# A change to a kernel

A Trainium2 kernel in Tile. Each change is traced through the code before it is run; then its result is given, and at the end why.

## The inputs

From the reference program:

~~~python
D_MODEL = 1024
BATCH = 1
SEQ = 512
DEPTH = 1
N_ATTN_HEADS = 8
SUB_HEAD_DIM = 64
V_HEAD_DIM = 2 * SUB_HEAD_DIM
ATTN_WIDTH = N_ATTN_HEADS * V_HEAD_DIM
ROPE_THETA = 10000.0
Q_BLOCK = 128
LAMBDA_BASE = 0.8
LAMBDA_AMP = 0.6
LAMBDA_RATE = 0.3
LRU_WIDTH = 1024
LRU_BLOCKS = 8
LRU_BLOCK_DIM = LRU_WIDTH // LRU_BLOCKS
CONV_WIDTH = 4
CONV_PAD_LEFT = (CONV_WIDTH - 1) // 2
CONV_PAD_RIGHT = CONV_WIDTH - 1 - CONV_PAD_LEFT
LRU_C = 8.0
N_DIRECTIONS = 2
N_GATED_BRANCHES = 2
PROJ_WIDTH = 3 * ATTN_WIDTH + 2 * LRU_WIDTH + N_GATED_BRANCHES * D_MODEL
SPLIT_POINTS = (ATTN_WIDTH, 2 * ATTN_WIDTH, 3 * ATTN_WIDTH,
                3 * ATTN_WIDTH + LRU_WIDTH, 3 * ATTN_WIDTH + 2 * LRU_WIDTH)
N_GROUPS = 4
EXPERTS_PER_GROUP = 4
N_EXPERTS = N_GROUPS * EXPERTS_PER_GROUP
TOP_K_IN_GROUP = 2
EXPERT_HIDDEN = 512
TOKEN_BLOCK = 128
RMS_EPS = 1e-6
kernel_name = "hybrid_diffattn_rglru_hmoe_encoder"
~~~

The reference program's inputs, by name, type and shape:

~~~text
x: float32 [1, 512, 1024]
norm1_gain: float32 [1, 1024]
w_in: float32 [1, 1024, 7168]
b_gates: float32 [1, 2048]
q_norm_gain: float32 [1, 64]
k_norm_gain: float32 [1, 64]
lambda_q1: float32 [1, 64]
lambda_k1: float32 [1, 64]
lambda_q2: float32 [1, 64]
lambda_k2: float32 [1, 64]
attn_subln_gain: float32 [1, 128]
w_attn_o: float32 [1, 1024, 1024]
conv_w: float32 [1, 4, 1024]
conv_b: float32 [1, 1024]
lru_wa: float32 [1, 2, 8, 128, 128]
lru_ba: float32 [1, 2, 1024]
lru_wi: float32 [1, 2, 8, 128, 128]
lru_bi: float32 [1, 2, 1024]
lru_lambda: float32 [1, 2, 1024]
w_lru_o: float32 [1, 1024, 1024]
w_out: float32 [1, 1024, 1024]
norm2_gain: float32 [1, 1024]
w_group_router: float32 [1, 1024, 4]
b_group_router: float32 [1, 4]
w_expert_router: float32 [1, 1024, 16]
b_expert_router: float32 [1, 16]
w_expert_gate: float32 [1, 16, 1024, 512]
w_expert_up: float32 [1, 16, 1024, 512]
w_expert_down: float32 [1, 16, 512, 1024]
~~~

## The kernel

This version passes the check below.

~~~python
import math
from contextlib import ExitStack
import numpy as np
import concourse.bass as bass
import concourse.tile as tile
from concourse import bass_utils, mybir
from concourse._compat import with_exitstack
F32 = mybir.dt.float32
F32R = mybir.dt.float32r
BF16 = mybir.dt.bfloat16
U32 = mybir.dt.uint32
I32 = mybir.dt.int32
AF = mybir.ActivationFunctionType
ALU = mybir.AluOpType
AX = mybir.AxisListType
P = 128
D = 1024
S = 512
KD = D // P
NT = S // P
NH = 8
EPS = 1e-6
LAM_INIT = 0.8 - 0.6 * math.exp(-0.3 * 0)
N_EXP = 16
HID = 512
CAP = 104
NR = -(-S // CAP)
RAW = 3
GATES = ((4, 7), (), (4, 7), (1, 3, 5, 7))
RAW1 = 9
HOLD = 4
SOON = 2
EARLY = 1
ONPOOL = ()
P0 = 2
BEHIND = 30
HEAD = 18000
VALUES = 2500
TURN = 1500
LOGITS = 1500
ROWS = S + P
PP = {}
_o = 0
for _n, _w in (("g1", 8), ("convw", 32), ("convb", 8), ("ba", 16), ("bi", 16), ("lam", 16),
               ("bg", 16), ("sub", 1), ("g2c", 8)):
    PP[_n] = (_o, _o + _w)
    _o += _w
NPP = _o
RW = {}
_o = 0
for _n, _w in (("qg", 64), ("kg", 64), ("lq1", 64), ("lk1", 64), ("lq2", 64), ("lk2", 64), ("g2", 1024), ("rb", 20)):
    RW[_n] = (_o, _o + _w)
    _o += _w
NRW = _o
CS = {}
_o = 0
for _n, _w in (("ident", P), ("tok", NT * 4), ("slot", 1), ("nslot", 1), ("beat", 32),
               ("cos", NT * 32), ("sin", NT * 32), ("tri", P), ("iota", P)):
    CS[_n] = (_o, _o + _w)
    _o += _w
NCS = _o
NCS0, NCS1 = CS["cos"][0], CS["tri"][0]
def _constants():
    c = np.zeros((P, NCS), np.float32)
    p = np.arange(P)
    def put(n, v):
        c[:, CS[n][0]:CS[n][1]] = np.asarray(v, np.float32).reshape(P, -1)
    put("ident", np.eye(P))
    put("tri", p[:, None] < p[None, :])
    put("iota", np.broadcast_to(p[None, :] + 1, (P, P)))
    pos = np.arange(S, dtype=np.float32)
    inv = np.float32(10000.0) ** (-np.arange(0, 64, 2, dtype=np.float32) / np.float32(64))
    ang = (pos[:, None] * inv[None, :].astype(np.float32)).astype(np.float32)
    put("cos", np.cos(ang).reshape(NT, P, 32).transpose(1, 0, 2))
    put("sin", np.sin(ang).reshape(NT, P, 32).transpose(1, 0, 2))
    tok = np.zeros((P, NT, 4))
    tok[:, :, 0] = 1.0
    tok[:, :, 1] = p[:, None]
    tok[:, :, 2] = P * np.arange(NT)[None, :]
    put("tok", tok)
    put("slot", S + p)
    put("nslot", -(S + p))
    i, j = np.arange(4)[:, None], np.arange(4)[None, :]
    put("beat", np.broadcast_to(np.concatenate([j < i, j > i], 1).reshape(1, 32), (P, 32)))
    return c
def _bc(ap, axis, n):
    a = ap.unsqueeze(axis)
    shape = list(a.shape)
    shape[axis] = n
    return a.broadcast_to(shape)
@with_exitstack
def hybrid_layer(ctx, tc, x, w_in, w_ao, w_lo, w_out, w_lg, w_rt, w_eg, w_eu, w_ed, pp, rw, cst, out):
    nc = tc.nc
    PE, ACT, DVE, POOL = nc.tensor, nc.scalar, nc.vector, nc.gpsimd
    mm = PE.matmul
    def f(ap):
        return ap.bitcast(F32)
    const = ctx.enter_context(tc.tile_pool(name="const", bufs=1))
    par = ctx.enter_context(tc.tile_pool(name="par", bufs=1))
    keep = ctx.enter_context(tc.tile_pool(name="keep", bufs=1))
    wraw = ctx.enter_context(tc.tile_pool(name="wraw", bufs=RAW))
    wspl = ctx.enter_context(tc.tile_pool(name="wspl", bufs=4))
    psp = ctx.enter_context(tc.tile_pool(name="psp", bufs=1, space=bass.MemoryType.PSUM))
    dram = ctx.enter_context(tc.tile_pool(name="dscr", bufs=1, space=bass.MemoryType.DRAM))
    def pj(name):
        return psp.tile([P, 512], F32, tag="J", name=name, bufs=2)
    def pss(name):
        return psp.tile([P, 512], F32, tag="S", name=name, bufs=3)
    def pm(name, dt=F32):
        return psp.tile([P, 512], dt, tag="M", name=name, bufs=3)
    C = const.tile([P, NCS0], F32, name="cst_sb")
    nc.gpsimd.dma_start(C, cst[:, 0:NCS0])
    PPt = const.tile([P, NPP], F32, name="pp_sb")
    nc.gpsimd.dma_start(PPt, pp)
    NRW1 = RW["g2"][0]
    n1 = tc.alloc_tile_pool(name="n1", bufs=1, side="right")
    R1 = n1.tile([P, NRW1], F32, name="rw_sb")
    nc.gpsimd.dma_start(R1, rw[0:1, 0:NRW1].broadcast_to([P, NRW1]))
    T1 = n1.tile([P, NCS1 - NCS0], F32, name="cst_tab")
    nc.gpsimd.dma_start(T1, cst[:, NCS0:NCS1])
    def cs(n):
        return C[:, CS[n][0]:CS[n][1]]
    def prm(n):
        return PPt[:, PP[n][0]:PP[n][1]]
    def row(n):
        return R1[:, RW[n][0]:RW[n][1]]
    places = {"rope": (keep, 1), "u0": (keep, 1), "u1": (keep, 1), "u2": (keep, 1), "raw": (wraw, RAW)}
    def unit(tag, shape, dt, name):
        pool, n = places[tag]
        return pool.tile(shape, dt, tag=tag, name=name, bufs=n)
    ident = cs("ident")
    mhalf = const.tile([P, 32], F32, name="mhalf")
    POOL.memset(mhalf, -0.5)
    def rpow(dst, src):
        n = src.free_size()
        return POOL.tensor_tensor(dst, src, mhalf[:, :n], op=ALU.pow)
    def split(dst_hi, dst_lo, src, eng=DVE):
        ACT.copy(dst_hi, src)
        eng.tensor_tensor(dst_lo, src, f(dst_hi), op=ALU.subtract)
    def load_split(src, name, behind=()):
        hs, ls_ = [], []
        for i in range(2):
            t = wraw.tile([P, 1024], F32, tag="raw", name=f"{name}_r{i}")
            nc.sync.dma_start(t, src[:, i * 1024:(i + 1) * 1024])
            hi = wspl.tile([P, 1024], F32R, tag="whi", name=f"{name}_h{i}")
            lo = wspl.tile([P, 1024], F32R, tag="wlo", name=f"{name}_l{i}")
            with ExitStack() as order:
                for ins in behind[i:i + 1]:
                    order.enter_context(tc.issue_after(ins))
                split(hi, lo, t)
            hs += [hi[:, q * 256:(q + 1) * 256] for q in range(4)]
            ls_ += [lo[:, q * 256:(q + 1) * 256] for q in range(4)]
        return hs, ls_
    def mm3(ps, wh, wl, ah, al, first=True, last=True):
        mm(ps, wh, ah, start=first, stop=False)
        mm(ps, wh, al, start=False, stop=False)
        return mm(ps, wl, ah, start=False, stop=last)
    hmp = ctx.enter_context(tc.tile_pool(name="hm", bufs=1))
    hT = [hmp.tile([P, KD, S], F32R, tag=f"hm{i}", name=f"hT{i}") for i in range(2)]
    xs = n1.tile([P, NT, D], F32, name="xs")
    for t in range(NT):
        nc.sync.dma_start(xs[:, t], x[t * P:(t + 1) * P])
    st1 = n1.tile([P, 3, NT], F32, name="st1")
    sqj = n1.tile([P, D], F32, name="sqj")
    for t in range(NT):
        ACT.activation(sqj, xs[:, t], AF.Square, accum_out=st1[:, 0, t:t + 1])
        lms = DVE.tensor_scalar(st1[:, 1, t:t + 1], st1[:, 0, t:t + 1], 1.0 / D, EPS, op0=ALU.mult, op1=ALU.add)
        lpw = rpow(st1[:, 2, t:t + 1], st1[:, 1, t:t + 1])
        if t < NT - 2:
            DVE.tensor_scalar(xs[:, t], xs[:, t], st1[:, 2, t:t + 1], None, op0=ALU.mult)
    with tc.issue_after(lms.ins):
        for t in range(NT - 2, NT):
            for c in range(2 if t == NT - 1 else 1):
                sl = slice(c * 512, (c + 1) * 512) if t == NT - 1 else slice(None)
                lsc = DVE.tensor_scalar(xs[:, t, sl], xs[:, t, sl], st1[:, 2, t:t + 1], None, op0=ALU.mult)
    g1 = prm("g1")
    for k in range(KD):
        ps = pm(f"hps{k}")
        for t in range(NT):
            PE.transpose(ps[:, t * P:(t + 1) * P], xs[:, t, k * P:(k + 1) * P], ident)
        la = ACT.activation(hT[0][:, k], ps, AF.Copy, scale=g1[:, k:k + 1])
        if k == 2:
            la2 = la
        ld = DVE.scalar_tensor_tensor(hT[1][:, k], ps, g1[:, k:k + 1], f(hT[0][:, k]), op0=ALU.mult, op1=ALU.subtract)
    par_order = ExitStack()
    for i_ in (la, ld, lpw):
        par_order.enter_context(tc.issue_after(i_.ins))
    hb = par.tile([P, 64], F32, name="hb")
    DVE.tensor_scalar(hb[:, 0:16], prm("ba"), 0.5, None, op0=ALU.mult)
    DVE.tensor_scalar(hb[:, 16:32], prm("bi"), 0.5, None, op0=ALU.mult)
    DVE.tensor_scalar(hb[:, 32:48], prm("bg"), 0.5, None, op0=ALU.mult)
    sp = n1.tile([P, 8, 16], F32, name="sp")
    lam_in = prm("lam")
    POOL.tensor_scalar(sp[:, 0], lam_in, -1.0, None, op0=ALU.mult)
    DVE.tensor_tensor(sp[:, 1], sp[:, 0], lam_in, op=ALU.min)
    ACT.activation(sp[:, 2], sp[:, 1], AF.Exp)
    POOL.tensor_scalar(sp[:, 3], sp[:, 2], 2.0, None, op0=ALU.add)
    POOL.memset(sp[:, 6], -1.0)
    POOL.tensor_tensor(sp[:, 3], sp[:, 3], sp[:, 6], op=ALU.pow)
    POOL.tensor_tensor(sp[:, 3], sp[:, 3], sp[:, 2], op=ALU.mult)
    POOL.tensor_tensor(sp[:, 4], sp[:, 3], sp[:, 3], op=ALU.mult)
    POOL.memset(sp[:, 5], 1.0 / 17)
    for kk in range(7, -1, -1):
        POOL.tensor_tensor(sp[:, 5], sp[:, 5], sp[:, 4], op=ALU.mult)
        POOL.tensor_scalar(sp[:, 5], sp[:, 5], 1.0 / (2 * kk + 1), None, op0=ALU.add)
    POOL.tensor_tensor(sp[:, 5], sp[:, 5], sp[:, 3], op=ALU.mult)
    POOL.tensor_scalar(sp[:, 5], sp[:, 5], 2.0, None, op0=ALU.mult)
    DVE.tensor_scalar(sp[:, 0], sp[:, 0], 0.0, None, op0=ALU.max)
    POOL.tensor_tensor(sp[:, 5], sp[:, 5], sp[:, 0], op=ALU.add)
    sp2 = par.tile([P, 2, 16], F32, name="sp2")
    POOL.tensor_scalar(sp2[:, 0], sp[:, 5], -4.0, None, op0=ALU.mult)
    POOL.tensor_scalar(sp2[:, 1], sp[:, 5], 2.0, None, op0=ALU.mult)
    NEGHC, HC2 = sp2[:, 0], sp2[:, 1]
    lt = n1.tile([P, 2, 64], F32, name="lt")
    ls = par.tile([P, 4], F32, name="ls")
    DVE.tensor_tensor(lt[:, 0], row("lq1"), row("lk1"), op=ALU.mult)
    DVE.tensor_tensor(lt[:, 1], row("lq2"), row("lk2"), op=ALU.mult)
    DVE.tensor_reduce(ls[:, 0:2], lt, axis=AX.X, op=ALU.add)
    ACT.activation(ls[:, 0:2], ls[:, 0:2], AF.Exp)
    DVE.tensor_tensor(ls[:, 2:3], ls[:, 1:2], ls[:, 0:1], op=ALU.subtract)
    DVE.tensor_scalar(ls[:, 3:4], ls[:, 2:3], -LAM_INIT, None, op0=ALU.add)
    NEGLAM = ls[:, 3:4]
    rope = unit("rope", [P, 4, NT, 64], F32, "rope")
    kg8 = n1.tile([P, 64], F32, name="kg8")
    POOL.tensor_scalar(kg8, row("kg"), 8.0, None, op0=ALU.mult)
    cosv = T1[:, 0:NT * 32].rearrange("p (t d) -> p t d", t=NT)
    sinv = T1[:, NT * 32:2 * NT * 32].rearrange("p (t d) -> p t d", t=NT)
    for qi, g in ((0, row("qg")), (1, kg8)):
        for h2 in range(2):
            sl = slice(32 * h2, 32 * h2 + 32)
            so = slice(32 - 32 * h2, 64 - 32 * h2)
            POOL.tensor_tensor(rope[:, 2 * qi, :, sl], cosv, _bc(g[:, sl], 1, NT), op=ALU.mult)
            sn = rope[:, 2 * qi + 1, :, sl]
            POOL.tensor_tensor(sn, sinv, _bc(g[:, so], 1, NT), op=ALU.mult)
            if h2 == 0:
                POOL.tensor_scalar(sn, sn, -1.0, None, op0=ALU.mult)
    subg = par.tile([P, 1], F32, name="subg")
    DVE.tensor_scalar(subg, prm("sub"), math.sqrt(P) * (1.0 - LAM_INIT), None, op0=ALU.mult)
    par_order.close()
    n1.release()
    held = []
    def h_(i, k):
        return hT[i][:, k]
    def go_on(last, n):
        for h in held:
            h[0] -= n
        due = [h for h in held if h[0] <= 0]
        for h in due:
            held.remove(h)
            with tc.issue_after(last.ins):
                h[1]()
    def proj_T(ps, w, cb, act):
        for k in range(KD):
            l = mm3(ps, w[0][k][:, cb * P:(cb + 1) * P], w[1][k][:, cb * P:(cb + 1) * P],
                act(0, k), act(1, k), k == 0, k == KD - 1)
            go_on(l, 3 * 512)
    def proj_N(ps, w, t, act):
        for k in range(KD):
            a, b = act[0][:, k, t * P:(t + 1) * P], act[1][:, k, t * P:(t + 1) * P]
            mm(ps, a, w[0][k], start=(k == 0), stop=False)
            mm(ps, a, w[1][k], start=False, stop=False)
            last = mm(ps, b, w[0][k], start=False, stop=(k == KD - 1))
            go_on(last, 3 * 256)
    gat = tc.alloc_tile_pool(name="gat", bufs=1)
    gT = gat.tile([P, KD, S], F32, name="gT")
    h2d = dram.tile([ROWS, D], F32, name="h2d")
    zt = gT[:, KD - 2:KD].rearrange("p k s -> p (k s)")
    with tc.issue_after(lpw.ins):
        POOL.memset(zt, 0.0)
        nc.gpsimd.dma_start(h2d[S:ROWS], zt)
        nc.gpsimd.dma_start(out[S:ROWS], zt)
    yp = tc.alloc_tile_pool(name="yl", bufs=1)
    yG = [yp.tile([P, 2, S], F32, tag=f"y{j}", name=f"yG{j}") for j in range(4)]
    yT = [[None] * 4, [None] * 4]
    lp = tc.alloc_tile_pool(name="lru", bufs=1, side="right", reuse_waits="tile")
    xpt = [lp.tile([P, S + 3], F32, name=f"xp{i}") for i in range(2)]
    for xp_ in xpt:
        DVE.memset(xp_[:, 0:1], 0.0)
        DVE.memset(xp_[:, S + 1:S + 3], 0.0)
    convw, convb = prm("convw").rearrange("p (b j) -> p b j", b=8), prm("convb")
    def gate_pieces(i, dst):
        w = []
        def piece(cb):
            if cb == 0:
                w.extend(load_split(w_in[20 + i], f"wg{i}"))
            j = 2 * i + cb
            ps = pj(f"gps{j}")
            proj_T(ps, w, cb, h_)
            ACT.activation(dst[:, j % 8], ps, AF.Tanh, bias=hb[:, 32 + j:33 + j], scale=0.5)
        return [lambda: piece(0), lambda: piece(1)]
    def gate_chunk(i, dst):
        for p_ in gate_pieces(i, dst):
            p_()
    def y_chunk(j, behind=()):
        wy = load_split(w_in[16 + j], f"wy{j}", behind)
        for cb in range(2):
            ps = pj(f"yps{j}{cb}")
            proj_T(ps, wy, cb, h_)
            ACT.copy(yG[j][:, cb], ps)
    def lru_front(j):
        wx = load_split(w_in[12 + j], f"wx{j}")
        wgr = wraw.tile([P, 1024], F32, tag="raw", name=f"wgr{j}")
        nc.sync.dma_start(wgr, w_lg[j])
        wgh = wspl.tile([P, 1024], F32R, tag="whi", name=f"wgh{j}")
        wgl = wspl.tile([P, 1024], F32R, tag="wlo", name=f"wgl{j}")
        split(wgh, wgl, wgr)
        ua = []
        tz = lp.tile([P, 4, S], F32, tag="tz", name=f"tz{j}", bufs=2)
        tu = lp.tile([P, 4, S], F32, tag="tu", name=f"tu{j}", bufs=2)
        for cb in range(2):
            c = 2 * j + cb
            ps = pm(f"xps{c}")
            proj_T(ps, wx, cb, h_)
            xp = xpt[c % 2]
            ACT.copy(xp[:, 1:S + 1], ps)
            xr = lp.tile([P, S], F32, tag="xr", name=f"xr{c}", bufs=2)
            ACT.activation(xr, xp[:, 0:S], AF.Identity, bias=convb[:, c:c + 1], scale=convw[:, c, 0:1])
            for jj in range(1, 4):
                DVE.scalar_tensor_tensor(xr, xp[:, jj:jj + S], convw[:, c, jj:jj + 1], xr, op0=ALU.mult, op1=ALU.add)
            xrh = lp.tile([P, S], F32R, tag="xrh", name=f"xrh{c}")
            xrl = lp.tile([P, S], F32R, tag="xrl", name=f"xrl{c}")
            split(xrh, xrl, xr)
            for d in range(2):
                pg = [pss(f"lg{c}_{d}{ai}") for ai in range(2)]
                for ai in range(2):
                    wsl = slice(((cb * 2 + d) * 2 + ai) * P, ((cb * 2 + d) * 2 + ai + 1) * P)
                    mm3(pg[ai], wgh[:, wsl], wgl[:, wsl], xrh, xrl)
                col = d * 8 + c
                tr = tz[:, cb * 2 + d]
                ACT.activation(tr, pg[0], AF.Tanh, bias=hb[:, col:col + 1], scale=0.5)
                av = lp.tile([P, S], F32, tag=f"av{cb}{d}", name=f"av{c}_{d}", bufs=2)
                ACT.activation(av, tr, AF.Exp, bias=NEGHC[:, col:col + 1], scale=NEGHC[:, col:col + 1])
                ACT.activation(tr, tr, AF.Tanh, bias=HC2[:, col:col + 1], scale=HC2[:, col:col + 1])
                ti = tu[:, 2 * d + cb]
                ACT.activation(ti, pg[1], AF.Tanh, bias=hb[:, 16 + col:17 + col], scale=0.5)
                DVE.scalar_tensor_tensor(ti, ti, 1.0, xr, op0=ALU.add, op1=ALU.mult)
                ua.append(av)
        return ua, tz, tu
    def lru_back(j, ua, tz, tu):
        ACT.activation(tz, tz, AF.Sqrt)
        for cb in range(2):
            c = 2 * j + cb
            hs = []
            for d in range(2):
                av, ti = ua[cb * 2 + d], tu[:, 2 * d + cb]
                tzz = tz[:, cb * 2 + d]
                DVE.scalar_tensor_tensor(tzz, av, 1.0, tzz, op0=ALU.add, op1=ALU.mult)
                DVE.tensor_tensor(ti, ti, tzz, op=ALU.mult)
                sl = slice(None) if d == 0 else slice(None, None, -1)
                DVE.tensor_tensor_scan(ti[:, sl], av[:, sl], ti[:, sl], 0.0, op0=ALU.mult, op1=ALU.add)
                hs.append(ti)
            DVE.tensor_tensor(hs[0], hs[0], hs[1], op=ALU.add)
            DVE.scalar_tensor_tensor(hs[0], hs[0], 0.5, yG[j][:, cb], op0=ALU.mult, op1=ALU.mult)
        for i in range(2):
            if i and j < 3:
                yT[i][j] = unit(f"u{j}", [P, 2, S], F32R, f"yT{i}{j}")
            else:
                yT[i][j] = yp.tile([P, 2, S], F32R, tag=f"yl{j}" if i else f"y{j}", name=f"yT{i}{j}")
        split(yT[0][j], yT[1][j], tu[:, 0:2])
    y_chunk(0, (lsc.ins, la2.ins))
    f0 = lru_front(0)
    y_chunk(1)
    f1 = lru_front(1)
    y_chunk(2)
    y_chunk(3)
    for j in range(4):
        ACT.activation(yG[j], yG[j], AF.Gelu_apprx_tanh)
    lru_back(0, *f0)
    f2 = lru_front(2)
    gate_chunk(4, gT)
    gate_chunk(5, gT)
    lru_back(1, *f1)
    f3 = lru_front(3)
    lru_back(2, *f2)
    gate_chunk(6, gT)
    gate_chunk(7, gT)
    lru_back(3, *f3)
    lp.release()
    late = ctx.enter_context(tc.tile_pool(name="late", bufs=1, side="right", reuse_waits="tile"))
    for tag in ("qr", "va", "vb", "q", "k0", "k1", "ee", "PT"):
        places[tag] = late, 2
    places["g2"] = late, 1
    g2r = unit("g2", [P, D], F32, "g2r")
    rbr = late.tile([P, 20], F32, name="rbr")
    wrt = late.tile([P, KD, 20], F32, name="wrt")
    at = tc.alloc_tile_pool(name="att", bufs=1, side="right", reuse_waits="tile")
    class Pair:
        pass
    def qk_half(pr, qi, tp):
        j = pr.j
        if tp == 0:
            pr.w = load_split(w_in[4 * qi + j], f"wqk{qi}{j}")
            pr.qr[qi] = unit("qr", [P, NT, 256], F32, f"qr{qi}{j}")
            pr.ss = at.tile([P, NT, 4], F32, tag="ss", name=f"ss{qi}{j}", bufs=2)
        qr, ss = pr.qr[qi], pr.ss
        ps = pj(f"qps{qi}{j}{tp}")
        for t2 in range(2):
            proj_N(ps[:, t2 * 256:(t2 + 1) * 256], pr.w, 2 * tp + t2, hT)
        tsl = slice(2 * tp, 2 * tp + 2)
        sq = at.tile([P, S], F32, tag="tmp", bufs=2, name=f"sq{qi}{j}{tp}")
        ACT.activation(sq, ps, AF.Square)
        DVE.tensor_reduce(ss[:, tsl], sq.rearrange("p (t s d) -> p t s d", t=2, s=4), axis=AX.X, op=ALU.add)
        DVE.tensor_scalar(ss[:, tsl], ss[:, tsl], 64 * EPS, None, op0=ALU.add)
        ssf = ss[:, tsl].rearrange("p t s -> p (t s)")
        ps4 = ps.rearrange("p (t s d) -> p t s d", t=2, s=4)
        r4 = qr[:, tsl].rearrange("p t (s d) -> p t s d", s=4)
        t2t = at.tile([P, 2, 4, 64], F32, tag="tmp", bufs=2, name=f"t2{qi}{j}{tp}")
        rs_ = at.tile([P, 8], F32, tag="rk", bufs=2, name=f"rk{qi}{j}{tp}")
        rpow(rs_, ssf)
        DVE.tensor_tensor(r4, ps4, _bc(rope[:, 2 * qi, tsl], 2, 4), op=ALU.mult)
        for h2 in range(2):
            sl = slice(32 * h2, 32 * h2 + 32)
            so = slice(32 - 32 * h2, 64 - 32 * h2)
            DVE.tensor_tensor(t2t[:, :, :, sl], ps4[:, :, :, so],
                              _bc(rope[:, 2 * qi + 1, tsl, sl], 2, 4), op=ALU.mult)
        r3 = qr[:, tsl].rearrange("p t (s d) -> p (t s) d", s=4)
        POOL.tensor_tensor(r4, r4, t2t, op=ALU.add)
        POOL.tensor_tensor(r3, r3, _bc(rs_, 2, 64), op=ALU.mult)
    def v_half(pr, tp):
        j = pr.j
        if tp == 0:
            pr.w = load_split(w_in[8 + j], f"wv{j}")
            pr.vhl = {}
        vhl = unit("vb" if tp else "va", [P, 2, 2, 256], F32R, f"vhl{j}{tp}")
        ps = pj(f"vps{j}{tp}")
        for t2 in range(2):
            proj_N(ps[:, t2 * 256:(t2 + 1) * 256], pr.w, 2 * tp + t2, hT)
        ps4 = ps.rearrange("p (t s d) -> p t s d", t=2, s=2)
        ACT.copy(vhl[:, :, :, 0:P], ps4)
        DVE.tensor_tensor(vhl[:, :, :, P:256], ps4, f(vhl[:, :, :, 0:P]), op=ALU.subtract)
        pr.vhl[tp] = vhl
    def stack(pr, hh, qi):
        j = pr.j
        ps = pm(f"tps{qi}{j}{hh}")
        for t in range(NT):
            PE.transpose(ps[:, t * P:(t + 1) * P], pr.qr[qi][:, t, hh * P:(hh + 1) * P], ident)
        names = ("q",) if qi == 0 else ("k0", "k1")
        st = [unit(n, [P, 2, S], F32R, f"st_{n}{j}{hh}") for n in names]
        for s in range(2):
            own, oth = slice(64 * s, 64 * s + 64), slice(64 - 64 * s, 128 - 64 * s)
            a = st[0][:, s]
            ACT.copy(a[own], ps[own])
            DVE.tensor_tensor(a[oth], ps[own], f(a[own]), op=ALU.subtract)
            pr.st[hh, qi, s, 0] = a
            if qi:
                b = st[1][:, s]
                ACT.copy(b[oth], ps[own])
                DVE.tensor_copy(b[own], a[oth])
                pr.st[hh, qi, s, 1] = b
    def new_pair(j):
        pr = Pair()
        pr.j, pr.qr, pr.st, pr.s0s, pr.on = j, {}, {}, {}, {}
        return pr
    def scores(pr, hh, t):
        h = 2 * pr.j + hh
        if t == 0:
            pr.s0s[hh] = at.tile([P, NT], F32, tag="s0s", name=f"s0s{h}", bufs=2)
            pr.on[hh] = at.tile([P, NT, P], F32, tag="on", name=f"on{h}", bufs=2)
        mx = at.tile([P, 6], F32, tag="mx", name=f"mx{h}{t}", bufs=3)
        ee = unit("ee", [P, 2, S], F32, f"ee{h}{t}")
        for c in range(2):
            ps = pss(f"sps{h}{t}{c}")
            q = pr.st[hh, 0, c, 0][:, t * P:(t + 1) * P]
            mm(ps, q, pr.st[hh, 1, c, 0], start=True, stop=False)
            l = mm(ps, q, pr.st[hh, 1, c, 1], start=False, stop=True)
            go_on(l, 2 * 512)
            DVE.tensor_reduce(mx[:, c:c + 1], ps, axis=AX.X, op=ALU.max, negate=True)
            ACT.activation(ee[:, c], ps, AF.Exp, bias=mx[:, c:c + 1],
                           accum_out=(pr.s0s[hh][:, t:t + 1] if c == 0 else mx[:, 3:4]))
        return mx, ee
    def apply_v(pr, hh, t, mx, ee):
        h = 2 * pr.j + hh
        DVE.reciprocal(mx[:, 4:5], mx[:, 3:4])
        DVE.scalar_tensor_tensor(mx[:, 5:6], pr.s0s[hh][:, t:t + 1], NEGLAM, mx[:, 4:5], op0=ALU.mult, op1=ALU.mult)
        DVE.scalar_tensor_tensor(ee[:, 0], ee[:, 1], mx[:, 5:6], ee[:, 0], op0=ALU.mult, op1=ALU.add)
        pt = pm(f"pps{h}{t}")
        for kb in range(NT):
            PE.transpose(pt[:, kb * P:(kb + 1) * P], ee[:, 0, kb * P:(kb + 1) * P], ident)
        PT = unit("PT", [P, 2, S], F32R, f"PT{h}_{t}")
        split(PT[:, 0], PT[:, 1], pt)
        def outputs():
            po = pm(f"ops{h}{t}")
            for i in range(2):
                for kb in range(NT):
                    mm(po[:, 0:256], PT[:, i, kb * P:(kb + 1) * P], pr.vhl[kb // 2][:, kb % 2, hh],
                       start=(kb == 0 and i == 0), stop=(kb == NT - 1 and i == 1))
            ACT.copy(pr.on[hh][:, t], po[:, P:256])
            DVE.tensor_tensor(pr.on[hh][:, t], pr.on[hh][:, t], po[:, 0:P], op=ALU.add)
            if t == NT - 1:
                finish_head(pr, hh)
        held.append([VALUES, outputs])
    def finish_head(pr, hh):
        h = 2 * pr.j + hh
        on, s0s = pr.on[hh], pr.s0s[hh]
        so = at.tile([P, 3, NT], F32, tag="so", name=f"so{h}", bufs=2)
        sj = at.tile([P, P], BF16, tag="sj", name=f"sj{h}")
        for t in range(NT):
            ACT.activation(sj, on[:, t], AF.Square, accum_out=so[:, 0, t:t + 1])
        DVE.scalar_tensor_tensor(so[:, 1], s0s, P * EPS, s0s, op0=ALU.mult, op1=ALU.mult)
        DVE.tensor_tensor(so[:, 1], so[:, 1], so[:, 0], op=ALU.add)
        rpow(so[:, 2], so[:, 1])
        POOL.tensor_tensor(on, on, _bc(so[:, 2], 2, P), op=ALU.mult)
        def turn():
            pt = pm(f"otp{h}")
            for t in range(NT):
                PE.transpose(pt[:, t * P:(t + 1) * P], on[:, t], ident)
            if pr.j < 3:
                ACT.activation(oT[pr.j][:, hh], pt, AF.Copy, scale=subg)
            else:
                hi, lo = new_o(h)
                ACT.activation(hi, pt, AF.Copy, scale=subg)
                DVE.scalar_tensor_tensor(lo, pt, subg, f(hi), op0=ALU.mult, op1=ALU.subtract)
        held.append([HEAD, turn])
    oS = {}
    def new_o(h):
        o = unit(("qr", "qr", "va", "vb", "q", "k0", "k1", "ee")[h], [P, 2, S], F32R, f"o{h}")
        oS[h] = o[:, 0], o[:, 1]
        return oS[h]
    def split_o(h):
        split(*new_o(h), oT[h // 2][:, h % 2])
    def pieces(pr):
        return [lambda qi=qi, tp=tp: qk_half(pr, qi, tp) for qi in range(2) for tp in range(2)] + \
               [lambda tp=tp: v_half(pr, tp) for tp in range(2)]
    def lru_out(i):
        w = load_split(w_lo[i], f"wlo{i}")
        for cb in range(2):
            j = 2 * i + cb
            ps = pj(f"lps{j}")
            proj_T(ps, w, cb, lambda i_, k: yT[i_][k // 2][:, k % 2])
            DVE.scalar_tensor_tensor(gT[:, j], gT[:, j], 1.0, ps, op0=ALU.add, op1=ALU.mult)
    nc.gpsimd.dma_start(wrt, w_rt)
    nc.gpsimd.dma_start(g2r, rw[0:1, RW["g2"][0]:RW["g2"][1]].broadcast_to([P, D]))
    nc.gpsimd.dma_start(rbr, rw[0:1, RW["rb"][0]:RW["rb"][1]].broadcast_to([P, 20]))
    DVE.scalar_tensor_tensor(wrt, wrt, math.sqrt(D), _bc(prm("g2c"), 2, 20), op0=ALU.mult, op1=ALU.mult)
    POOL.tensor_scalar(g2r, g2r, math.sqrt(D), None, op0=ALU.mult)
    pr = new_pair(0)
    pcs = pieces(pr)
    lru_out(0)
    pcs[0]()
    pcs[1]()
    lru_out(1)
    pcs[2]()
    pcs[3]()
    lru_out(2)
    stack(pr, 0, 0)
    stack(pr, 0, 1)
    pcs[4]()
    pcs[5]()
    lru_out(3)
    yp.release()
    oT = [unit(f"u{j}", [P, 2, S], F32, f"oT{j}") for j in range(3)]
    gap = tc.alloc_tile_pool(name="ga", bufs=1, reuse_waits="tile")
    gA = gap.tile([P, KD, S], F32, name="gA")
    gates = [p_ for i in range(4) for p_ in gate_pieces(i, gA)]
    for j in range(4):
        nxt = new_pair(j + 1) if j < 3 else None
        beside = [[] for _ in range(2 * NT)]
        beside[0] += [lambda: stack(pr, 1, 0)]
        beside[1] += [lambda: stack(pr, 1, 1)]
        if nxt:
            for n, p_ in zip((0, 1, 2, 3, 5, 6), pieces(nxt)):
                beside[n].append(p_)
            beside[5].append(lambda: stack(nxt, 0, 0))
            beside[6].append(lambda: stack(nxt, 0, 1))
            for n in GATES[j]:
                beside[n].append(gates.pop(0))
        else:
            for n, h in ((2, 0), (2, 1), (3, 2), (4, 3), (5, 4), (6, 5)):
                beside[n].append(lambda h=h: split_o(h))
            for n in GATES[j]:
                beside[n].append(gates.pop(0))
        steps = [(hh, t) for hh in range(2) for t in range(NT)]
        sm = {0: scores(pr, *steps[0])}
        for n, (hh, t) in enumerate(steps):
            for p_ in beside[n][:-1]:
                p_()
            if n + 1 < len(steps):
                sm[n + 1] = scores(pr, *steps[n + 1])
            apply_v(pr, hh, t, *sm.pop(n))
            for p_ in beside[n][-1:]:
                p_()
        pr = nxt
    mT = [hmp.tile([P, KD, S], F32R, tag=f"hm{i}", name=f"mT{i}") for i in range(2)]
    for i in range(4):
        w = load_split(w_ao[i], f"wao{i}")
        for cb in range(2):
            j = 2 * i + cb
            ps = pj(f"aps{j}")
            proj_T(ps, w, cb, lambda i_, k: oS[k][i_])
            DVE.scalar_tensor_tensor(gA[:, j], gA[:, j], 1.0, ps, op0=ALU.add, op1=ALU.mult)
            DVE.tensor_tensor(gA[:, j], gA[:, j], gT[:, j], op=ALU.add)
            ACT.activation(mT[0][:, j], gA[:, j], AF.Copy, scale=0.5)
            DVE.scalar_tensor_tensor(mT[1][:, j], gA[:, j], 0.5, f(mT[0][:, j]), op0=ALU.mult, op1=ALU.subtract)
    at.release()
    gap.release()
    gat.release()
    mraw1 = ctx.enter_context(tc.tile_pool(name="mraw1", bufs=1, side="right", reuse_waits="tile"))
    places["mr"] = mraw1, RAW1 - 3
    places["h2"] = mraw1, 2
    places["sq"] = mraw1, 1
    x2 = [unit(tag, [P, D], F32, f"x2_{tag}") for tag in ("u0", "u1", "u2", "rope")]
    h2 = {}
    x2Ts = unit("sq", [P, 2, 512], F32, "x2Ts")
    npost = [0]
    for t in range(NT):
        nc.gpsimd.dma_start(x2[t], x[t * P:(t + 1) * P])
    ms = ctx.enter_context(tc.tile_pool(name="ms", bufs=1, side="right", reuse_waits="tile"))
    rp = tc.alloc_tile_pool(name="router", bufs=1, side="right", reuse_waits="tile")
    st2 = rp.tile([P, 5, NT], F32, name="st2")
    rs = st2[:, 4]
    lg = rp.tile([P, NT, 5, 4], F32, name="lg")
    lg1 = rp.tile([P, NT, 20], F32, name="lg1")
    goh = rp.tile([P, NT, 4], F32, name="goh")
    cnt = rp.tile([P, NT, 5, 4], F32, name="cnt")
    o1 = rp.tile([P, NT, 16], F32, name="o1")
    sqj2 = rp.tile([P, 512], BF16, name="sqj2")
    sel = ms.tile([P, NT, 16], BF16, name="sel")
    rank = ms.tile([P, NT, 16], F32, name="rank")
    rt = ms.tile([P, 2, P], F32, name="rt")
    nc.gpsimd.dma_start(rt, cst[:, NCS1:NCS].rearrange("p (c i) -> p c i", c=2))
    tri = rp.tile([P, P], BF16, name="tri")
    DVE.tensor_copy(tri, rt[:, 0])
    ones = rp.tile([P, P], BF16, name="ones")
    DVE.memset(ones, 1.0)
    V = ms.tile([P, NT, 16, 10], BF16, name="V")
    DVE.tensor_copy(V[:, :, :, 0:4], _bc(cs("tok").rearrange("p (t c) -> p t c", t=NT), 2, 16))
    iota, slot, nslot = rt[:, 1], cs("slot"), cs("nslot")
    def post(t, part, c0, c1, then, eng=None):
        n = c1 - c0
        sq_ = ACT.activation(sqj2[:, 0:n], x2[t][:, c0:c1], AF.Square, accum_out=st2[:, part, t:t + 1])
        pt = pm(f"x2ps{t}{part}")
        for k in range(n // P):
            PE.transpose(pt[:, k * P:(k + 1) * P], x2[t][:, c0 + k * P:c0 + (k + 1) * P], ident)
        x2T = x2Ts[:, npost[0] % 2, 0:n]
        npost[0] += 1
        c_ = ACT.copy(x2T, pt[:, 0:n])
        def logits():
            pl = pss(f"lps2{t}{part}")
            for k in range(n // P):
                mm(pl[:, 0:20], x2T[:, k * P:(k + 1) * P], wrt[:, c0 // P + k], start=(k == 0), stop=(k == n // P - 1))
            return then(pl[:, 0:20])
        held.append([LOGITS, logits])
        return c_.ins
    def residual(t, ps, c0, c1):
        xsl = x2[t][:, c0:c1]
        DVE.tensor_tensor(xsl, xsl, ps, op=ALU.add)
    def scaled(eng, t, c0, c1):
        i = t // 2, c0 // 512
        if c0 % 512 == 0 and t % 2 == 0:
            h2[i] = unit("h2", [P, 2, 512], F32, f"h2_{t}{c0}")
        half = h2[i][:, t % 2]
        i_ = eng.tensor_tensor(half[:, c0 % 512:(c1 - 1) % 512 + 1], x2[t][:, c0:c1], g2r[:, c0:c1], op=ALU.mult)
        if c1 % 512 == 0:
            nc.sync.dma_start(h2d[t * P:(t + 1) * P, c1 - 512:c1], half)
        return i_.ins
    def post_a(t):
        scaled(POOL, t, 0, 512)
        post(t, 0, 0, 512, lambda pl: DVE.tensor_copy(lg1[:, t], pl))
    def post_b(t):
        scaled(POOL, t, 512, 768)
        post(t, 1, 512, 768, lambda pl: DVE.tensor_tensor(lg1[:, t], lg1[:, t], pl, op=ALU.add))
        DVE.scalar_tensor_tensor(st2[:, 3, t:t + 1], st2[:, 0, t:t + 1], D * EPS, st2[:, 1, t:t + 1],
                                 op0=ALU.add, op1=ALU.add)
    for i in range(3):
        w = load_split(w_out[i], f"wo{i}")
        for tp in range(2):
            ps = pj(f"wops{i}{tp}")
            for t2 in range(2):
                proj_N(ps[:, t2 * 256:(t2 + 1) * 256], w, 2 * tp + t2, mT)
            for t in (2 * tp, 2 * tp + 1):
                residual(t, ps[:, (t % 2) * 256:(t % 2 + 1) * 256], i * 256, (i + 1) * 256)
                if i:
                    held.append([TURN, lambda t=t, i=i: (None, post_a, post_b)[i](t)])
    beat = _bc(cs("beat").rearrange("p (i j) -> p i j", i=4), 1, 5)
    pr = pss("rank")
    def route(t):
        l_ = lg[:, t]
        bt = rp.tile([P, 5, 4, 8], F32, tag="bt", name=f"bt{t}")
        DVE.tensor_tensor(bt[:, :, :, 0:4], _bc(l_, 2, 4), _bc(l_, 3, 4), op=ALU.is_ge)
        DVE.tensor_tensor(bt[:, :, :, 4:8], _bc(l_, 2, 4), _bc(l_, 3, 4), op=ALU.is_gt)
        DVE.tensor_tensor(bt, bt, beat, op=ALU.mult)
        DVE.tensor_reduce(cnt[:, t], bt, axis=AX.X, op=ALU.add)
        DVE.tensor_scalar(goh[:, t], cnt[:, t, 0], 0.5, None, op0=ALU.is_lt)
        sel_ = DVE.scalar_tensor_tensor(sel[:, t].rearrange("p (g e) -> p g e", g=4), cnt[:, t, 1:5], 1.5, _bc(goh[:, t], 2, 4),
                                 op0=ALU.is_lt, op1=ALU.mult)
        DVE.scalar_tensor_tensor(o1[:, t].rearrange("p (g e) -> p g e", g=4), cnt[:, t, 1:5], 0.5, _bc(goh[:, t], 2, 4),
                                 op0=ALU.is_lt, op1=ALU.mult)
        block = pr[:, 16 * t:16 * (t + 1)]
        mm(block, tri, sel[:, t], start=(t == 0), stop=True)
        rank_(t)
        block = pr[:, 16 * (t + 1):16 * (t + 2)]
        for u in range(t + 1):
            mm(block, ones, sel[:, u], start=(u == 0), stop=(t == NT - 1 and u == t))
        return sel_.ins
    def rank_(t):
        DVE.scalar_tensor_tensor(rank[:, t], pr[:, 16 * t:16 * (t + 1)], 1.0, sel[:, t], op0=ALU.add, op1=ALU.mult)
    class Slots:
        def __init__(self, e, r, pool, n):
            self.e, self.r, self.pool, self.n = e, r, pool, n
            self.M = pool.tile([P, NT, CAP], BF16, tag="M", name=f"M{e}_{r}", bufs=2)
            self.ps = pm(f"slt{e}_{r}")
            self.sums = pool.tile([CAP, 4], F32, tag="svt", name=f"svt{e}_{r}", bufs=6)
            self.ix = pool.tile([CAP, 1], U32, tag="ix", name=f"ix{e}_{r}", bufs=6)
            self.wt, self.rs = self.sums[:, 1:2], self.sums[:, 2:3]
        def some(self, t0, t1):
            e, r, M, n = self.e, self.r, self.M, self.n
            rr = rank[:, t0:t1, e]
            if r:
                rr = self.pool.tile([P, NT], F32, tag="rr", name=f"rr{e}_{r}")
                DVE.tensor_scalar(rr, rank[:, :, e], float(-r * CAP), None, op0=ALU.add)
            DVE.tensor_tensor(M[:, t0:t1], _bc(iota[:, 0:CAP], 1, t1 - t0), _bc(rr, 2, CAP), op=ALU.is_equal)
            for t in range(t0, t1):
                mm(self.ps[0:CAP, 0:n], M[:, t], V[:, t, e, 0:n], start=(t == 0), stop=(t == NT - 1))
        def sum_(self, i0, i1):
            ps = self.ps[0:CAP, 1 + 3 * i0:1 + 3 * i1].rearrange("p (a b) -> p a b", b=3)
            DVE.tensor_reduce(self.sums[:, i0:i1], ps, axis=AX.X, op=ALU.add)
        def ids(self):
            sums = self.sums
            self.sum_(0, self.n // 3)
            DVE.tensor_scalar(sums[:, 3:4], self.ps[0:CAP, 0:1], nslot[0:CAP], slot[0:CAP], op0=ALU.mult, op1=ALU.add)
            return DVE.tensor_tensor(self.ix, sums[:, 3:4], sums[:, 0:1], op=ALU.add)
        def weights(self):
            for t in range(NT):
                mm(self.ps[0:CAP, 4:10], self.M[:, t], V[:, t, self.e, 4:10], start=(t == 0), stop=(t == NT - 1))
            self.sum_(1, 3)
    def post_c(t):
        rs_ = st2[:, 4, t:t + 1]
        def then(pl):
            DVE.scalar_tensor_tensor(lg[:, t].rearrange("p g e -> p (g e)"), pl, rs_, lg1[:, t], op0=ALU.mult, op1=ALU.add)
            return route(t)
        c_ = post(t, 2, 768, D, then)
        DVE.tensor_tensor(st2[:, 3, t:t + 1], st2[:, 3, t:t + 1], st2[:, 2, t:t + 1], op=ALU.add)
        rpow(rs_, st2[:, 3, t:t + 1])
        DVE.scalar_tensor_tensor(lg1[:, t], lg1[:, t], rs_, rbr, op0=ALU.mult, op1=ALU.add)
        return c_
    w = load_split(w_out[3], "wo3")
    for t in range(NT):
        ps = pj(f"wopt{t}")
        proj_N(ps[:, 0:256], w, t, mT)
        residual(t, ps[:, 0:256], 768, D)
        if t < NT - 1:
            held.append([TURN, lambda t=t: (post_c(t), scaled(POOL, t, 768, D), nc.gpsimd.dma_start(out[t * P:(t + 1) * P], x2[t]))])
    while held:
        held.pop(0)[1]()
    sq3 = post_c(NT - 1)
    h2_3 = scaled(POOL, NT - 1, 768, D)
    last_logits = held.pop(0)[1]
    sel3 = last_logits()
    first = Slots(0, 0, ms, 4)
    with tc.issue_after(sel3):
        first.some(0, NT - 1)
    def gather(ix, dst):
        return nc.gpsimd.indirect_dma_start(out=dst, out_offset=None, in_=h2d,
                                     in_offset=bass.IndirectOffsetOnAxis(ap=ix, axis=0))
    def scatter_add(ix, src):
        nc.gpsimd.indirect_dma_start(out=out, out_offset=bass.IndirectOffsetOnAxis(ap=ix, axis=0),
                                     in_=src, in_offset=None, compute_op=ALU.add)
    hx = hmp.tile([P, KD, S], F32R, tag="hm0", name="hx").rearrange("p k s -> p (k s)")
    hy = f(hmp.tile([P, KD, S], F32R, tag="hm1", name="hy").rearrange("p k s -> p (k s)"))
    def place(buf, n, e):
        i = 2 * n + e % 2
        return buf[:, i * D:(i + 1) * D]
    ids = {}
    def tokens(e):
        if e:
            sl = Slots(e, 0, ms, 4 if e == 1 else 10)
            sl.some(0, NT)
        else:
            sl = first
            sl.some(NT - 1, NT)
        i_ = sl.ids()
        xg = place(hy, 0, e)[0:CAP]
        ids[e] = sl, xg
        return i_, gather(sl.ix, xg)
    ix0, g0 = tokens(0)
    with tc.issue_after(ix0.ins):
        ix1, g1 = tokens(1)
    w_order = ExitStack()
    for i_ in (ix1, g1):
        w_order.enter_context(tc.issue_after(i_.ins))
    gl, el = lg[:, :, 0], lg[:, :, 1:5].rearrange("p t g e -> p t (g e)")
    gm = rp.tile([P, NT], F32, name="gm")
    DVE.tensor_reduce(gm, gl, axis=AX.X, op=ALU.max)
    ge_ = rp.tile([P, NT, 4], F32, name="gexp")
    DVE.tensor_tensor(ge_, gl, _bc(gm, 2, 4), op=ALU.subtract)
    ACT.activation(ge_, ge_, AF.Exp)
    gw = rp.tile([P, NT], F32, name="gw")
    DVE.tensor_reduce(gw, ge_, axis=AX.X, op=ALU.add)
    DVE.reciprocal(gw, gw)
    o2 = rp.tile([P, NT, 16], F32, name="o2")
    DVE.tensor_tensor(o2, sel, o1, op=ALU.subtract)
    m12 = rp.tile([P, 2, NT], F32, name="m12")
    comb = rp.tile([P, NT, 16], F32, name="comb")
    for i, o_ in enumerate((o1, o2)):
        DVE.tensor_tensor(comb, o_, el, op=ALU.mult)
        DVE.tensor_reduce(m12[:, i], comb, axis=AX.X, op=ALU.add)
    w2 = rp.tile([P, 3, NT], F32, name="w2")
    DVE.tensor_tensor(w2[:, 0], m12[:, 1], m12[:, 0], op=ALU.subtract)
    ACT.activation(w2[:, 0], w2[:, 0], AF.Exp)
    DVE.tensor_scalar(w2[:, 1], w2[:, 0], 1.0, None, op0=ALU.add)
    DVE.reciprocal(w2[:, 1], w2[:, 1])
    DVE.tensor_tensor(w2[:, 1], w2[:, 1], gw, op=ALU.mult)
    DVE.tensor_tensor(w2[:, 1], w2[:, 1], rs, op=ALU.mult)
    DVE.tensor_tensor(w2[:, 2], w2[:, 1], w2[:, 0], op=ALU.mult)
    DVE.tensor_tensor(o1, o1, _bc(w2[:, 1], 2, 16), op=ALU.mult)
    DVE.tensor_tensor(o2, o2, _bc(w2[:, 2], 2, 16), op=ALU.mult)
    DVE.tensor_tensor(comb, o1, o2, op=ALU.add)
    for part in range(3):
        DVE.tensor_copy(V[:, :, :, 7 + part], _bc(rs, 2, 16))
        if part < 2:
            DVE.tensor_tensor(rs, rs, V[:, :, 0, 7 + part], op=ALU.subtract)
    for part in range(3):
        lv = DVE.tensor_copy(V[:, :, :, 4 + part], comb)
        if part < 2:
            DVE.tensor_tensor(comb, comb, V[:, :, :, 4 + part], op=ALU.subtract)
    cmax = rp.tile([P, 1], F32, name="cmax")
    DVE.tensor_reduce(cmax, pr[:, 16 * NT:16 * (NT + 1)], axis=AX.X, op=ALU.max)
    cmi = ms.tile([P, 1], I32, name="cmi")
    DVE.tensor_copy(cmi, cmax)
    nc.gpsimd.dma_start(out[S - P:S], x2[NT - 1])
    w_order.close()
    rp.release()
    mo = ctx.enter_context(tc.tile_pool(name="moe", bufs=1, side="right", reuse_waits="tile"))
    raws = ["va", "vb", "PT", "PT", "ee", "k1", "q", "k0", "qr", "qr", "va", "vb", "q", "k0", "k1", "ee"] + \
        ["mr"] * (RAW1 - 3) + ["raw"] * RAW + ["sq", "u0", "u1", "u2", "rope", "h2", "h2", "g2"]
    nload = [0]
    def load(src, name):
        t = unit(raws[nload[0] % len(raws)], [P, 1024], F32, name)
        nload[0] += 1
        if BEHIND < nload[0] <= len(raws):
            with tc.issue_after(g1.ins):
                nc.gpsimd.dma_start(t, src)
        else:
            nc.sync.dma_start(t, src)
        return t
    def load_split_e(src, name):
        t = load(src, name)
        with ExitStack() as order:
            if SOON < nload[0] <= HOLD:
                order.enter_context(tc.issue_after(sq3))
                order.enter_context(tc.issue_after((lv if nload[0] > SOON + EARLY else ix1).ins))
                order.enter_context(tc.issue_after(h2_3))
            return split_e(t, name, POOL if nload[0] in ONPOOL else DVE)
    def split_e(t, name, eng=DVE):
        hi = wspl.tile([P, 1024], F32R, tag="whi", name=name + "_h")
        lo = wspl.tile([P, 1024], F32R, tag="wlo", name=name + "_l")
        split(hi, lo, t, eng)
        return hi, lo
    identc = ident[0:CAP, 0:CAP]
    def part(buf, n, e):
        return place(buf, n, e)[:, 0:KD * CAP].rearrange("p (k c) -> p k c", k=KD)
    def turn(name, src, k0, dst):
        ps = pm(name)
        for k in range(4):
            tr_ = PE.transpose(ps[:, k * CAP:(k + 1) * CAP], src[:, (k0 + k) * P:(k0 + k + 1) * P], identc)
        v = ps[:, 0:4 * CAP].rearrange("p (k c) -> p k c", k=4)
        if len(dst) == 2:
            split(*dst, v)
        else:
            ACT.copy(dst[0], v)
        return tr_.ins
    def prep(e):
        xs_ = [part(hx, i, e) for i in range(2)]
        return xs_, [lambda k0=k0: turn(f"xgp{e}{k0}", ids[e][1], k0, [q[:, k0:k0 + 4] for q in xs_]) for k0 in (0, 4)]
    def gate_up(e, gi, wsrc, x_, between):
        pg = pj(f"mgu{e}{gi}")
        for c in range(4):
            wh, wl = load_split_e(wsrc[e, c], f"we{e}{gi}{c}")
            for kk in range(2):
                k = 2 * c + kk
                mm3_(pg[0:CAP], x_[0][:, k], x_[1][:, k], wh[:, kk * HID:(kk + 1) * HID], wl[:, kk * HID:(kk + 1) * HID],
                     k == 0, k == KD - 1)
            for p_ in between.get(c, ()):
                p_()
        return pg[0:CAP]
    def mm3_(ps, ah, al, wh, wl, first, last):
        mm(ps, ah, wh, start=first, stop=False)
        mm(ps, ah, wl, start=False, stop=False)
        mm(ps, al, wh, start=False, stop=last)
    si_ins = []
    def hidden(i, sl, pg, pu):
        i %= 2
        si = place(hy, 1, 1)[0:CAP, i * HID:(i + 1) * HID]
        ACT.activation(si, pg, AF.Silu, scale=sl.rs)
        si_ins.append(DVE.scalar_tensor_tensor(si, si, sl.wt, pu, op0=ALU.mult, op1=ALU.mult).ins)
        return si
    def down(e, ht, between):
        py = [pss(f"py{e}{n}")[0:CAP] for n in range(2)]
        raw = [load(w_ed[e, k], f"wd{e}{k}") for k in range(4)]
        order = ExitStack()
        for k in range(4):
            if e == N_EXP - 1 and k == 1:
                order.enter_context(tc.issue_after(si_ins[-1]))
            wh, wl = split_e(raw[k], f"wd{e}{k}")
            for n in range(2):
                sl = slice(n * 512, (n + 1) * 512)
                mm3_(py[n], ht[0][:, k], ht[1][:, k], wh[:, sl], wl[:, sl], k == 0, k == 3)
            for p_ in between.get(k, ()):
                p_()
        add_out(ids[e][0].ix, py, place(hy, 1, 0)[0:CAP])
        order.close()
    def add_out(ix, py, y):
        for n in range(2):
            ACT.copy(y[:, n * 512:(n + 1) * 512], py[n])
        scatter_add(ix, y)
    def hid_t(name, dt=F32R):
        return mo.tile([P, 4, CAP], dt, tag=name[0:2], name=name)
    xe, todo = prep(0)
    with tc.issue_after([p_() for p_ in todo][-1]):
        tokens(2)
    hid = {}
    for e in range(N_EXP + 1):
        if e < N_EXP:
            if e < 2:
                ids[e][0].weights()
        early = {}
        if e:
            hid[e - 1] = [hid_t(f"hh{e - 1}"), hid_t(f"hl{e - 1}")]
            tr = lambda: turn(f"hpt{e - 1}", si, 0, hid[e - 1])
            early = {1: [tr]}
        if e < N_EXP:
            pg = gate_up(e, 0, w_eg, xe, early)
        else:
            tr()
        if e + 1 < N_EXP:
            xn, todo = prep(e + 1)
        else:
            xn, todo = None, []
        if e + 3 < N_EXP:
            todo = todo + [lambda: tokens(e + 3)]
        if e:
            down(e - 1, hid[e - 1], dict(enumerate([p_] for p_ in todo)))
        if e < N_EXP:
            pu = gate_up(e, 1, w_eu, xe, {} if e else {P0: todo})
            si = hidden(e, ids[e][0], pg, pu)
        xe = xn
    hf2 = hmp.tile([P, KD, S], F32, tag="hm0", name="hf2").rearrange("p k s -> p (k s)")
    rv = nc.values_load(cmi[0:1, 0:1], min_val=0, max_val=S)
    with tc.If(rv > CAP):
        for e in range(N_EXP):
            for r in range(1, NR):
                sl = Slots(e, r, ms, 10)
                sl.some(0, NT)
                sl.ids()
                xg = place(hy, 0, r)[0:CAP]
                gather(sl.ix, xg)
                xf = part(hf2, 0, r)
                for k0 in (0, 4):
                    turn(f"fxp{e}_{r}{k0}", xg, k0, [xf[:, k0:k0 + 4]])
                pgu = []
                for gi, wsrc in ((0, w_eg), (1, w_eu)):
                    pg = pj(f"fgu{e}{r}{gi}")[0:CAP]
                    for c in range(4):
                        w = load(wsrc[e, c], f"fw{e}{r}{gi}{c}").rearrange("p (a b) -> p a b", a=2)
                        for kk in range(2):
                            k = 2 * c + kk
                            mm(pg, xf[:, k], w[:, kk], start=(k == 0), stop=(k == KD - 1))
                    pgu.append(pg)
                si = hidden(r, sl, *pgu)
                hf = hid_t(f"hhf{e}_{r}", F32)
                turn(f"fpt{e}{r}", si, 0, [hf])
                py = [pss(f"fpy{e}_{r}{n}")[0:CAP] for n in range(2)]
                for k in range(4):
                    w = load(w_ed[e, k], f"fwd{e}{r}{k}")
                    for n in range(2):
                        mm(py[n], hf[:, k], w[:, n * 512:(n + 1) * 512], start=(k == 0), stop=(k == 3))
                add_out(sl.ix, py, place(hy, 1, 0)[0:CAP])
def kernel(**inputs):
    import concourse.bacc as _bacc
    from concourse.bass_utils import run_bass_kernel_spmd as _run
    g = {k: np.asarray(v) for k, v in inputs.items()}
    def cols(w):
        n = w.shape[1]
        return w.reshape(KD, P, n // 256, 256).transpose(2, 1, 0, 3).reshape(n // 256, P, 2048)
    def ppart(a):
        a = a.reshape(-1, KD, P)
        return a.transpose(2, 0, 1).reshape(P, -1)
    pp = np.zeros((P, NPP), np.float32)
    def put(n, v):
        pp[:v.shape[0], PP[n][0]:PP[n][1]] = v
    put("g1", ppart(g["norm1_gain"][0]))
    put("convw", g["conv_w"][0].reshape(4, KD, P).transpose(2, 1, 0).reshape(P, 32))
    put("convb", ppart(g["conv_b"][0]))
    put("ba", ppart(g["lru_ba"][0]))
    put("bi", ppart(g["lru_bi"][0]))
    put("lam", ppart(g["lru_lambda"][0]))
    put("bg", ppart(g["b_gates"][0]))
    put("sub", g["attn_subln_gain"][0].reshape(P, 1))
    put("g2c", ppart(g["norm2_gain"][0]))
    rw = np.concatenate([g["q_norm_gain"][0], g["k_norm_gain"][0], g["lambda_q1"][0], g["lambda_k1"][0],
                         g["lambda_q2"][0], g["lambda_k2"][0], g["norm2_gain"][0], g["b_group_router"][0],
                         g["b_expert_router"][0]]).reshape(1, NRW)
    wa, wi = g["lru_wa"][0], g["lru_wi"][0]
    wlg = np.stack([wa, wi], axis=0).reshape(2, 2, 4, 2, P, P)
    wlg = wlg.transpose(2, 4, 3, 1, 0, 5).reshape(4, P, 1024)
    wrt = np.concatenate([g["w_group_router"][0], g["w_expert_router"][0]], axis=1)
    wrt = wrt.reshape(KD, P, 20).transpose(1, 0, 2)
    def gu(w):
        return w.reshape(N_EXP, 4, 2, P, HID).transpose(0, 1, 3, 2, 4).reshape(N_EXP, 4, P, 1024)
    wd = g["w_expert_down"][0].reshape(N_EXP, 4, P, D)
    arr = {
        "x": g["x"][0],
        "w_in": cols(g["w_in"][0]),
        "w_ao": cols(g["w_attn_o"][0]),
        "w_lo": cols(g["w_lru_o"][0]),
        "w_out": cols(g["w_out"][0]),
        "w_lg": wlg,
        "w_rt": wrt,
        "w_eg": gu(g["w_expert_gate"][0]),
        "w_eu": gu(g["w_expert_up"][0]),
        "w_ed": wd,
        "pp": pp,
        "rw": rw,
        "cst": _constants(),
    }
    nc = _bacc.Bacc("TRN2", target_bir_lowering=False, num_devices=1)
    arrays, args = {}, []
    for name, a in arr.items():
        a = np.ascontiguousarray(a)
        arrays[f"in_{name}_dram"] = a
        args.append(nc.dram_tensor(f"in_{name}_dram", a.shape, mybir.dt.from_np(a.dtype), kind="ExternalInput").ap())
    out = nc.dram_tensor("out_0_dram", (ROWS, D), F32, kind="ExternalOutput").ap()
    with tile.TileContext(nc) as tc:
        hybrid_layer(tc, *args, out)
    r = _run(nc, [arrays], core_ids=[0])
    return r.results[0]["out_0_dram"][:S].reshape(1, S, D)
~~~

## The check

Each version is built for the chip and then run in the instruction-level simulator with its race detector on. The run must end, and the outputs must be finite and agree with the reference within bounds. A version can fail by a data race, a semaphore race, a deadlock, NaN or inf, wrong values, a read of memory that it has not written, or a refusal by the build. The simulator fills memory that was never written with NaN and refuses most reads of bytes that still belong to an earlier tile. Tile gives a tile its slot at its first write; tiles of one tag take their slots in the order in which the code first writes them, while other ready work may be reordered; a deadlock over slots is found when the kernel is built.

## Change 1, to the kernel above

~~~diff
--- before.py
+++ after.py
@@ -25,7 +25,7 @@
 HID = 512
 CAP = 104
 NR = -(-S // CAP)
-RAW = 3
+RAW = 5
 GATES = ((4, 7), (), (4, 7), (1, 3, 5, 7))
 RAW1 = 9
 HOLD = 4
@@ -99,7 +99,7 @@
     par = ctx.enter_context(tc.tile_pool(name="par", bufs=1))
     keep = ctx.enter_context(tc.tile_pool(name="keep", bufs=1))
     wraw = ctx.enter_context(tc.tile_pool(name="wraw", bufs=RAW))
-    wspl = ctx.enter_context(tc.tile_pool(name="wspl", bufs=4))
+    wspl = ctx.enter_context(tc.tile_pool(name="wspl", bufs=3))
     psp = ctx.enter_context(tc.tile_pool(name="psp", bufs=1, space=bass.MemoryType.PSUM))
     dram = ctx.enter_context(tc.tile_pool(name="dscr", bufs=1, space=bass.MemoryType.DRAM))
     def pj(name):
~~~

### Trace

1. The diff, hunk by hunk.
- Hunk 1, `RAW = 5`: the `wraw` pool and `places["raw"]` get 5 slots of tag "raw", each [128,1024] fp32 or 4096 B per partition. The list `raws` gains two "raw" entries, going from 16+6+3+8 = 33 to 35. This moves the bound in `BEHIND < nload[0] <= len(raws)`.
- Hunk 2, `wspl` bufs 4 to 3: tags "whi" and "wlo" each have 3 slots of 4096 B. No PSUM bank changes.

2. Space. Before, wraw held 3×4096 = 12288 B and wspl held 2×4×4096 = 32768 B, 45056 B together. After, wraw holds 20480 B and wspl 24576 B, again 45056 B. Both pools open before `hmp` and live to the end, so every later pool starts at the same offset.

3. `load_split` holds two whi and two wlo per call. Do any consumers need a fourth slot before one is freed?
- `y_chunk(0)` takes slots 0 and 1. Its readers are `proj_T(ps, wy, cb, h_)` for cb 0 and 1.
- `lru_front(0)` writes wx0_h0 to the third slot. wx0_h1 waits for wy0_h0, whose readers depend only on hT, wy0 and the J banks.
- `split(wgh, wgl, wgr)` is the third live tile. wx is read by `proj_T(ps, wx, cb, h_)` for cb 0 and 1, and wgh by `mm3(pg[ai], ...)` after each of them. The peak is wx_h0, wx_h1 and wgh, exactly 3, which fits with none spare.
- `y_chunk(1)` waits for wx0_h0, whose last read is proj_T cb=1, k=3. That needs an M bank and nothing from wy1.
- `lru_front(3)` follows the same count, after `lru_back(1)`.

4. `behind` in y_chunk(0) places the splits after `lsc.ins` and `la2.ins`. Neither instruction reads a wspl tile, so no edge runs back from a slot wait.

5. The attention pieces span two calls: `pr.w` is loaded at tp 0 and read again at tp 1, and gate weights are loaded at piece(0) and read at piece(1). The trace for j=0, with GATES (4,7):
- n=0 loads wq (2 live) and n=1 finishes it. n=2 and 3 do the same for wk.
- n=4 loads gate 0 (2 live), which stays live until piece(1) at n=7.
- n=5 runs `v_half(tp=0)`, whose `load_split(w_in[8 + j], ...)` needs two more slots, for 4 live. This is the constant of the passing code.

6. Does the shortage at step 5 close a cycle? wv_h0 takes the third slot. wv_h1 needs wg0_h0 or wv_h0 released.
- wv_h0 is read by `proj_N` at t2=0 (k 0..3), at t2=1 and at tp=1. The t2=1 matmuls write columns 256:512 of the same PSUM tile with `start=(k == 0)`, and tp=1 uses another J tile.
- wg0_h0 is freed once piece(1) k=0..3 has run. Ready work may be reordered, so these could run early, but `ps = pj("gps1")` is a tile of tag J, and tiles of one tag are first written in code order.
- The J order is gps0 (n=4), vps10 (n=5), vps11 (n=6), gps1 (n=7), with bufs=2.

7. The J slots by hand.
- gps0 completes, because both of its weights are resident, and the Tanh frees it.
- vps10 is first written at k=0 with wv_h0. It is freed only after the ACT copy and DVE subtract, which need k=4..7 and therefore wv_h1.
- vps11 takes the second slot, and it too needs wv_h1 to finish.
- gps1 must come after vps11's first write and needs a free J slot. Both are held by tiles waiting on wv_h1.
- wg0_h0 and wg0_h1 therefore cannot be freed.

8. The remaining exit is the release of wv_h0. Its readers are k=0..3 of four groups: vps10 t2 0 and 1, and vps11 t2 0 and 1. Freeing it needs t2=1 k=0..3 to issue before t2=0 k=4..7 in the same bank. The Trainium skill, PSUM — Partial Sum Buffer, states that a first_mm matmul clears the written bits of the whole bank on its quadrants, and that the open group's next matmul then overwrites. Its warning is that this raises no error. Under same-bank ordering of these writes, t2=1 stays behind t2=0 k=7, which needs wv_h1. The scheduler's lines are not printed. On the printed code, the cycle runs wv_h1 → wg0_h0 → gps1 → J slot → vps10 → wv_h1. The `go_on` holds add only further edges. Pair j=2 repeats the pattern, while j=3 has gates alone (2 live).

9. Expert phase. `load_split_e` and `split_e` use one whi/wlo pair per chunk, each read by the next matmuls, so 3 slots suffice. In `down`, four raw tiles from consecutive `raws` entries fit their tags, and five "raw" entries match 5 slots. Loads 31 to 35 go through gpsimd after `g1`, an fp32 copy ordered by its tile.

10. Weighing. Space is unchanged and hunk 1 adds no fault. Hunk 2 leaves 3 slots where pair 0 holds gate 0 across the v load, and the J tag order blocks the early release. The forecast is a slot deadlock found at build. Wrong values from interleaved groups are a distant second.

Verdict before the run: it deadlocks (chance of passing: 6 in 100).

### Result

The version deadlocked.

~~~text
DeadlockException: Deadlock detected!
Tile x2_rope_5274 (needed by I-5279, InstDMACopy from kernel.py::606) is waiting for a slot of tag 'rope' of pool 'keep' (bufs=1); all of that tag's slots are held by rope_218.
Tile wv1_h1_2679 (needed by I-2681, InstTensorCopy from kernel.py::138) is waiting for a slot of tag 'whi' of pool 'wspl' (bufs=3); all of that tag's slots are held by wg0_h0_2618, wg0_h1_2624, wv1_h0_2673.
Tile x2_u0_5271 (needed by I-5276, InstDMACopy from kernel.py::606) is waiting for a slot of tag 'u0' of pool 'keep' (bufs=1); all of that tag's slots are held by oT0_2127.
Tile wv2_r0_3426 (needed by I-3427, InstDMACopy from kernel.py::144) is waiting for a slot of tag 'raw' of pool 'wraw' (bufs=5); all of that tag's slots are held by wqk02_r0_2985, wqk02_r1_2991, wqk12_r0_3210, wqk12_r1_3216, wv1_r1_2677.
Tile gps1_2880 (needed by I-2881, InstMatmult from kernel.py::155) is waiting for a slot of tag 'J' of pool 'psp' (bufs=2); all of that tag's slots are held by vps10_2684, vps11_2769.
Tile ee22_3093 (needed by I-3098, InstActivation from kernel.py::468) is waiting for a slot of tag 'ee' of pool 'late' (bufs=2); all of that tag's slots are held by ee20_2941, ee21_2963.
Tile sps231_3194 (needed by I-3195, InstMatmult from kernel.py::464) is waiting for a slot of tag 'S' of pool 'psp' (bufs=3); all of that tag's slots are held by sps220_3094, sps221_3099, sps230_3189.
If the tiles on a line above must be live at the same time, raise bufs= for their tag or give some of them another tag.
  line 1023, in kernel: with tile.TileContext(nc) as tc:
~~~

## Trying a fix

Steps 5 to 8 found this cycle: wv1_h1 lacks a whi slot (bufs=3, held by wg0_h0, wg0_h1, wv1_h0), and gps1 lacks J, held by vps10 and vps11. The wspl line triggered it. Both gate pieces must precede the v load, in pairs 0 and 2.

~~~diff
--- before.py
+++ after.py
@@ -27,5 +27,5 @@
 NR = -(-S // CAP)
 RAW = 5
-GATES = ((4, 7), (), (4, 7), (1, 3, 5, 7))
+GATES = ((4, 4), (), (4, 4), (1, 3, 5, 7))
 RAW1 = 9
 HOLD = 4
~~~

With both gate pieces at n=4, gps1 precedes vps10, so wg0_h0 can be freed for wv1_h1; at most 3 whi tiles are live. Space is unchanged. Step 7 of pairs 0 and 2 loses its piece, as pair 1 already does: two scores calls count 4096 against VALUES 2500. Head 5's turn reaches 18432 against HEAD 18000 before split_o(5). The remaining risk is the untested expert phase with 35 raws and two more loads on gpsimd. Chance of passing: 86 in 100.

The patched version passed the check.

The run confirms that `GATES` with (4, 4) in pairs 0 and 2 cures the fault and keeps both hunks; the patched version was not run on a chip. It gives up the gate matmuls at step 7 of those pairs. The cause says both pieces "must precede the v load", but (7, 7) would also keep them from spanning it. Pair 2 was mended in the same line and not tested alone.

## Why change 1 failed

Tile gives a slot at the first write and takes it back after the last reader, and tiles of one tag are first written in code order. A reader that would free a slot is therefore no help while its own output tile needs a slot of another tag, and every slot of that tag is held by an earlier tile that cannot finish without the slot to be freed.

Before the change the fourth slot of "whi" and "wlo" held the v load's second tile beside a gate's two tiles.

On a chip. The build stops while the instructions are being ordered, so no program exists and nothing reaches a chip.

The trace in hindsight. Steps 5 to 7 decided it: 2 + 2 live tiles against 3 slots, with the "J" order closing the cycle.

Step 8 rested on unprinted scheduler lines. The message settles that `wv1_h0` was not released early, but it does not state why. The patched version passes with both hunks in place, which bears out that 3 slots hold step 3's peak, step 9's "3 slots suffice" and step 10's "hunk 1 adds no fault". Step 10's distant second, wrong values from interleaved groups, did not show either: the patched version keeps the `proj_N` lines and its outputs agree with the reference.

To carry over. When `bufs` of a weight pool is lowered in Tile, count the live tiles per tag at every point where a load is shared by pieces issued several steps apart. For each waiting tile, check whether the reader that would free a slot itself waits on another tag whose slots are held by consumers of the waiting tile. Where it does, moving the pieces together, so that no other load falls between them, can lower the peak without another slot.
